# A change to a kernel

A Trainium2 kernel in Tile. Each change is traced through the code before it is run; then its result is given, and at the end why.

## The inputs

From the reference program:

~~~python
D_MODEL = 1024
BATCH = 1
SEQ = 512
DEPTH = 1
PLE_DIM = 256
D_FF = 4 * D_MODEL
EPS = 1e-6
RET_HEADS = 4
RET_DK = 128
RET_DV = 256
RET_CHUNK = 128
RET_QK = RET_HEADS * RET_DK
RET_V = RET_HEADS * RET_DV
ATT_PATTERNS = ((128, 1), (512, 4), (2048, 16))
N_GROUPS = len(ATT_PATTERNS)
ATT_HEADS = 4
ATT_HD = 128
ATT_W = ATT_HEADS * ATT_HD
ROPE_THETA = 10000.0
N_BRANCH = 2
IN_SIZES = (RET_QK, RET_QK, RET_V, RET_V,
            N_GROUPS * ATT_W, N_GROUPS * ATT_W, N_GROUPS * ATT_W,
            N_BRANCH * D_MODEL)
D_IN = int(sum(IN_SIZES))
IN_OFFSETS = tuple(int(o) for o in np.cumsum(IN_SIZES)[:-1])
kernel_name = "hybrid_gated_retention_dilated_attn_block"
_drawn_inputs = setup_inputs
def setup_inputs(seed: int = 0) -> dict:
    key = jax.random.key(seed)
    ks = jax.random.split(key, 20)
    f32 = jnp.float32
    def nrm(k, shape, scale):
        return jax.random.normal(k, shape, f32) * scale
    def gain(k, shape):
        return 1.0 + 0.02 * jax.random.normal(k, shape, f32)
    return {
        "x": nrm(ks[0], (BATCH, SEQ, D_MODEL), 1.0),
        "p": nrm(ks[1], (DEPTH, BATCH, SEQ, PLE_DIM), 1.0),
        "w_in": nrm(ks[2], (DEPTH, D_MODEL, D_IN), D_MODEL ** -0.5),
        "b_gate": nrm(ks[3], (DEPTH, N_BRANCH * D_MODEL), 0.01),
        "g_mix": gain(ks[4], (DEPTH, D_MODEL)),
        "q_gain": gain(ks[5], (DEPTH, N_GROUPS, ATT_HD)),
        "k_gain": gain(ks[6], (DEPTH, N_GROUPS, ATT_HD)),
        "ret_gn": gain(ks[7], (DEPTH, RET_V)),
        "w_ret_out": nrm(ks[8], (DEPTH, RET_V, D_MODEL), RET_V ** -0.5),
        "w_att_out": nrm(ks[9], (DEPTH, ATT_W, D_MODEL), ATT_W ** -0.5),
        "w_o": nrm(ks[10], (DEPTH, D_MODEL, D_MODEL), D_MODEL ** -0.5),
        "g_mlp": gain(ks[11], (DEPTH, D_MODEL)),
        "w_up": nrm(ks[12], (DEPTH, D_MODEL, D_FF), D_MODEL ** -0.5),
        "w_down": nrm(ks[13], (DEPTH, D_FF, D_MODEL), D_FF ** -0.5),
        "g_ple": gain(ks[14], (DEPTH, D_MODEL)),
        "w_ple_proj": nrm(ks[15], (DEPTH, PLE_DIM, D_MODEL), PLE_DIM ** -0.5),
        "w_ple_gate": nrm(ks[16], (DEPTH, D_MODEL, D_MODEL), D_MODEL ** -0.5),
    }
def setup_inputs(seed=0):
    import zlib
    import numpy as np
    out = dict(_drawn_inputs(seed))
    spreads = {}
    factors = {'b_gate': 28.29,
     'g_mix': 4.202,
     'q_gain': 39.781,
     'k_gain': 39.525,
     'ret_gn': 21.755,
     'g_mlp': 12.223,
     'g_ple': 200.0,
     'p': 8.0,
     'w_ple_proj': 8.0,
     'w_ple_gate': 8.0}
    for name, (base, spread) in spreads.items():
        noise = np.random.default_rng([zlib.crc32(name.encode()), seed]).standard_normal(out[name].shape)
        drawn = base * np.exp(spread * noise) if base else spread * noise
        out[name] = __import__('jax').numpy.asarray(drawn.astype(out[name].dtype))
    for name, factor in factors.items():
        out[name] = (out[name] * factor).astype(out[name].dtype)
    return out
~~~

## The kernel

This version passes the check below. Parts that the changes do not touch are left out, as marked.

~~~python
from contextlib import ExitStack
import numpy as np
import concourse.bacc as bacc
import concourse.bass as bass
import concourse.tile as tile
from concourse import mybir
from concourse.bass_utils import run_bass_kernel_spmd
from concourse.masks import make_identity
F32 = mybir.dt.float32
F32R = mybir.dt.float32r
AF = mybir.ActivationFunctionType
ALU = mybir.AluOpType
AX = mybir.AxisListType
P = 128
S = 512
D = 1024
NT = S // P
KD = D // P
DFF = 4 * D
NF = DFF // 512
H = 4
HD = 128
NG = 3
DIL = 4
EPS = 1e-6
SCALE = HD ** -0.5
NEG = -3.0e38
WARM = 7
GG = (2, 4)
RQ, RK, RV, RG = 0, 512, 1024, 2048
AQ, AK, AV = 3072, 4608, 6144
GR, GA = 7680, 8704
def shape_constants():
    f = np.float32
    pos = np.arange(S, dtype=f)
    lin = np.arange(64, dtype=f) * f(1 / 63)
    ret = (1 / (10000.0 ** lin.astype(np.float64)).astype(f)).astype(f)
    rope = np.power(10000.0, (-np.arange(0, HD, 2, dtype=f) / f(HD)).astype(np.float64)).astype(f)
    cst = np.zeros((2, S, 2, HD), f)
    for n, fr in enumerate((rope, ret)):
        ang = (pos[:, None] * fr[None]).astype(np.float64)
        c, s = np.cos(ang).astype(f), np.sin(ang).astype(f)
        cst[n, :, 0] = np.concatenate([c, c], 1)
        cst[n, :, 1] = np.concatenate([-s, s], 1)
    i, j = np.arange(P)[:, None], np.arange(P)[None]
    mask = np.full((P, 4 * P), NEG, f)
    mask[:, 0:P][j >= i] = 0.0
    mask[:, P : 2 * P][j <= i] = 0.0
    mask[:, 2 * P : 3 * P][j <= i] = 0.0
    mask[:, 3 * P :][(j <= i) & ((i - j) % 4 == 0)] = 0.0
    log_g = np.log1p(-np.exp2(-5.0 - np.arange(H, dtype=np.float64)))
    dec = np.zeros((P, 2 * H + 1, P), f)
    for h in range(H):
        dec[:, h] = np.where(i <= j, np.exp(log_g[h] * np.maximum(j - i, 0)) * HD ** -0.5, 0.0)
        dec[:, H + h] = np.exp(log_g[h] * (j + 1))
        dec[:, 2 * H, h] = np.exp(log_g[h] * (P - 1 - i[:, 0])) * HD ** -0.5
    return {"c_rot": cst.reshape(2 * S, 2 * HD), "c_mask": mask, "c_dec": dec.reshape(P, -1)}
CHUNK_DECAY = [float(np.exp(P * np.log1p(-np.exp2(-5.0 - h)))) for h in range(H)]
def R(ap):
    return ap.bitcast(F32R)
class Block:
    def __init__(self, ctx, tc, a):
        self.tc, self.nc, self.a = tc, tc.nc, a
        pool = lambda n, b, **k: ctx.enter_context(tc.tile_pool(name=n, bufs=b, **k))
        self.const = pool("const", 1)
        self.wraw = pool("wraw", 6)
        self.wsp = pool("wsp", 4)
        self.bigp = pool("bigp", 16)
        self.tmpp = pool("tmpp", 12)
        self.tabp = pool("tabp", 4)
        self.sm = pool("sm", 8)
        self.psg = pool("psg", 4, space=bass.MemoryType.PSUM)
        self.psa = pool("psa", 4, space=bass.MemoryType.PSUM)
        self.dram = pool("dram", 1, space=bass.MemoryType.DRAM)
        self.n = 0
        self.ev = 0
        self.clock = 0
        self.queue = []
        self.done = set()
        self.pinned = False
        self.hook = None
        self.differences = {}
        self.plan, self.raws, self.loaded, self.used = [], [], [], 0
    def later(self, lag, fn, key=None):
        self.queue.append((self.clock + lag, fn, key))
    def pop(self, i):
        _, fn, key = self.queue.pop(i)
        fn()
        if key is not None:
            self.done.add(key)
    def tick(self):
        self.clock += 1
        for i, (ready, _, _) in enumerate(self.queue):
            if ready <= self.clock:
                self.pop(i)
                return
    def force(self, key):
        while key not in self.done:
            self.pop(0)
    def nm(self, s):
        self.n += 1
        return f"{s}{self.n}"
    def big(self, s="b"):
        return self.bigp.tile([P, 4, 512], F32, tag="big", name=self.nm(s))
    def tmp(self, s="t"):
        return self.tmpp.tile([P, 512], F32, tag="tmp", name=self.nm(s))
    def small(self, w, s="s"):
        return self.sm.tile([P, w], F32, tag=f"sm{w}", name=self.nm(s))
    def bank(self, s="pa"):
        return self.psa.tile([P, 512], F32, tag="psa", name=self.nm(s))
    def gbank(self, s="pg"):
        return self.psg.tile([P, 512], F32, tag="psg", name=self.nm(s))
    def evac(self, out, in_, scale=None):
        self.ev ^= 1
        if self.ev:
            self.nc.scalar.activation(out, in_, AF.Copy, **({} if scale is None else {"scale": scale}))
        elif scale is not None:
            self.nc.vector.tensor_scalar(out, in_, scale, None, op0=ALU.mult)
        else:
            self.nc.vector.tensor_copy(out, in_)
    AHEAD = 2
    def plan_rows(self, w, c0, nk, r0=0, g0=None):
        for u in range(nk // 2):
            self.plan.append((w[r0 + 256 * u : r0 + 256 * (u + 1), c0 : c0 + 512], None if g0 is None else g0 + 2 * u))
    def plan_seven(self, w, r0):
        q = lambda i, j, u: w[r0 + 512 * i + 256 * u : r0 + 512 * i + 256 * (u + 1), 512 * j : 512 * (j + 1)]
        n = len(self.plan)
        for u in range(2):
            self.plan.append(((q(1, 0, u), q(0, 0, u)), None))
            self.plan.append(((q(0, 1, u), q(1, 1, u)), None))
            self.plan.append((q(1, 1, u), None))
        for u in range(2):
            self.plan.append((q(0, 0, u), None))
        self.differences[n + 7] = [(n + 6 + u, n + 2 + 3 * u) for u in range(2)]
        for u in range(2):
            self.plan.append(((None, n + 6 + u, n + 2 + 3 * u), None))
        for u in range(2):
            self.plan.append(((q(1, 0, u), q(1, 1, u)), None))
        for u in range(2):
            self.plan.append(((q(0, 0, u), q(0, 1, u)), None))
    def plan_cols(self, w, c0, nk):
        for u in range(nk // 4):
            self.plan.append((w[512 * u : 512 * (u + 1), c0 : c0 + 256], None))
    def fetch(self, n):
        while len(self.raws) < min(len(self.plan), n):
            src, g0 = self.plan[len(self.raws)]
            add = None
            if isinstance(src, tuple):
                src, add = src[0], src[1:]
            if src is None:
                self.raws.append((self.raws[add[0]][0], add[1]))
                continue
            raw = self.wraw.tile([P, 1024], F32, tag="raw", name=self.nm("raw"))
            k = src.shape[0] // P
            raw = raw.rearrange("p (k n) -> p k n", k=k)
            rows = lambda v: v.rearrange("(k p) n -> p k n", p=P)
            self.nc.sync.dma_start(raw, rows(src))
            if add is not None:
                self.nc.gpsimd.dma_start(raw, rows(add[0]), accum_op=ALU.add)
            self.raws.append((raw, g0))
    def ahead(self, n):
        while len(self.loaded) < min(len(self.plan), self.used + n):
            i = len(self.loaded)
            self.fetch(i + 1)
            raw, g0 = self.raws[i]
            src = self.plan[i][0]
            if isinstance(src, tuple) and src[0] is None:
                g0 = None
            self.loaded.append(self.split_unit(raw, g0))
            for v, w in self.differences.get(i, ()):
                self.nc.vector.tensor_tensor(self.raws[v][0], self.raws[v][0], self.raws[w][0], op=ALU.subtract)
    def units(self, n):
        self.ahead(n + (0 if self.pinned else self.AHEAD))
        out = self.loaded[self.used : self.used + n]
        self.used += n
        return out
    def split_unit(self, raw, g0):
        nc = self.nc
        k = raw.shape[1]
        hi = self.wsp.tile([P, 1024], F32, tag="whi", name=self.nm("whi")).rearrange("p (k n) -> p k n", k=k)
        lo = self.wsp.tile([P, 1024], F32, tag="wlo", name=self.nm("wlo")).rearrange("p (k n) -> p k n", k=k)
# ... lines 182 to 191 left out
        else:
            for i in range(k):
                g = self.gcol[:, g0 + i : g0 + i + 1]
                self.pin(nc.scalar.activation(R(hi[:, i]), raw[:, i], AF.Copy, scale=g))
                nc.vector.scalar_tensor_tensor(R(lo[:, i]), raw[:, i], g, hi[:, i], op0=ALU.mult, op1=ALU.subtract)
        return R(hi), R(lo)
    def mm3(self, ps, sh, sl, mh, ml, first, last, more=False):
        t = self.nc.tensor
        t.matmul(ps, sh, mh, start=first, stop=False, skip_group_check=more)
        t.matmul(ps, sh, ml, start=False, stop=False, skip_group_check=more)
        t.matmul(ps, sl, mh, start=False, stop=last, skip_group_check=more)
    def rows_gemm(self, act, nk, consume, perm=False, group=2, need=None, halves=False, bank=None):
        banks = [None] * NT
        nu = nk // 2
        for u0 in range(0, nu, group):
            us = self.units(min(group, nu - u0))
            for t in range(NT):
                if need is not None:
                    need(t, u0)
                if u0 == 0:
                    banks[t] = (bank or self.gbank)()
                cols = [slice(0, 512)] if not (halves and t == NT - 1) else [slice(0, 256), slice(256, 512)]
                for c in cols:
                    if c.start:
                        banks[t] = self.gbank()
                    for u, (wh, wl) in enumerate(us):
                        for k in range(2):
                            kk = 2 * (u0 + u) + k
                            sh, sl = self.stat(act, kk, t, perm)
                            self.mm3(banks[t][:, c], sh, sl, wh[:, k, c], wl[:, k, c], kk == 0, kk == nk - 1)
                        if u0 + u < nu - 1:
                            self.tick()
                    if u0 + len(us) == nu:
                        if len(cols) > 1:
                            consume(t, banks[t], c)
                        else:
                            consume(t, banks[t])
                        self.tick()
    def stat(self, act, k, t, perm):
        out = []
        for part in act:
            c = part[k // 4][:, k % 4]
            out.append(R(c.rearrange("p (l r) -> p r l", r=DIL)[:, t] if perm else c[:, t * P : (t + 1) * P]))
        return out
    def cols_gemm(self, act, nk, consume):
        banks = [self.gbank(), self.gbank()]
        nu = nk // 4
        us = self.units(nu)
        for n in range(2):
            for u, (wh, wl) in enumerate(us):
                for k in range(4):
                    kk = 4 * u + k
                    c = slice(n * P, (n + 1) * P)
                    self.mm3(banks[n], wh[:, k, c], wl[:, k, c],
                             R(act[0][kk // 4][:, kk % 4]), R(act[1][kk // 4][:, kk % 4]),
                             kk == 0, kk == nk - 1)
                    if kk == nk - 1:
                        consume(n, banks[n])
                    if k % 2:
                        self.tick()
    def pin(self, ins):
        if self.pinned:
            self.tc.keep_in_program_order(ins)
    def rstd(self, ss, w, count):
        v, r = self.small(w, "v"), self.small(w, "r")
        self.nc.vector.tensor_scalar(v, ss, 1.0 / count, EPS, op0=ALU.mult, op1=ALU.add)
        self.nc.gpsimd.tensor_tensor(r, v, self.mhalf[:, :w], op=ALU.pow)
        return r
    def split_T(self, src, t, gcol, c, dst, bank=None):
        nc = self.nc
        for part in src:
# ... lines 263 to 266 left out
            for k in range(n):
# ... lines 268 to 273 left out
                nc.scalar.activation(R(hi), i, AF.Copy, scale=g)
                nc.vector.scalar_tensor_tensor(R(lo), i, g, hi, op0=ALU.mult, op1=ALU.subtract)
            if gcol is None:
                pv = ps.rearrange("p (k t) -> p k t", k=4)
# ... lines 278 to 281 left out
    def norm_T(self, x, t, goff, dst, key, lag):
        nc = self.nc
        ss = self.small(2, "ss")
        for h in range(2):
            j = self.tmp("j")
            self.pin(nc.scalar.activation(j, x[:, h * 512 : (h + 1) * 512], AF.Square, accum_out=ss[:, h : h + 1]))
        s1 = self.small(1, "s1")
        nc.vector.tensor_tensor(s1, ss[:, 0:1], ss[:, 1:2], op=ALU.add)
        r = self.rstd(s1, 1, D)
        for h in range(2):
            y = self.tmp("y")
            nc.vector.tensor_scalar(y, x[:, h * 512 : (h + 1) * 512], r, None, op0=ALU.mult)
            gain = None if goff is None else lambda k: self.gcol[:, goff + k : goff + k + 1]
            self.later(lag, lambda y=y, h=h: self.split_T([y], t, gain, 4 * h, dst), (key, t, h))
    def gain_row(self, name):
        out = []
        for h in range(2):
            g = self.a[name][0]
            t = self.tabp.tile([P, 512], F32, tag="tab", name=self.nm("gr"))
            self.nc.sync.dma_start(t, bass.AP(tensor=g.tensor, offset=g.offset + 512 * h, ap=[[0, P], [1, 512]]))
            out.append(t)
        return out
    def gain_T(self, x, t, h, gain, dst, key, lag, bank=None):
        y = x[:, h * 512 : (h + 1) * 512]
        if gain is not None:
            y = self.tmp("y")
            self.nc.vector.tensor_tensor(y, x[:, h * 512 : (h + 1) * 512], gain[h], op=ALU.mult)
        self.later(lag, lambda: self.split_T([y], t, None, 4 * h, dst, bank), (key, t, h))
    def mean_squares(self, x, v):
        nc = self.nc
        ss = self.small(2, "ss")
        for h in range(2):
            j = self.tmp("j")
            nc.scalar.activation(j, x[:, h * 512 : (h + 1) * 512], AF.Square, accum_out=ss[:, h : h + 1])
        s1 = self.small(1, "s1")
        nc.vector.tensor_tensor(s1, ss[:, 0:1], ss[:, 1:2], op=ALU.add)
        nc.vector.tensor_scalar(v, s1, 1.0 / D, EPS, op0=ALU.mult, op1=ALU.add)
    def new_act(self, nbig, s):
        return ([self.big(s + "h") for _ in range(nbig)], [self.big(s + "l") for _ in range(nbig)])
    def setup(self):
        nc, a = self.nc, self.a
        self.gcol = self.const.tile([P, 40], F32, name="gcol")
        xr = [self.big("xr") for _ in range(2)]
        self.x_cols = [xr[k // 4][:, k % 4] for k in range(KD)]
        for u in range(KD // 2):
            src, _ = self.plan[u]
            raw = self.wraw.tile([P, 1024], F32, tag="raw", name=self.nm("raw")).rearrange("p (k n) -> p k n", k=2)
# ... lines 329 to 344 left out
        self.ident = self.const.tile([P, P], F32, name="ident")
# ... lines 346 to 352 left out
        self.mhalf = self.const.tile([P, H], F32, name="mhalf")
        nc.gpsimd.memset(self.mhalf, -0.5)
    def load_tables(self):
        nc, a = self.nc, self.a
        self.rot_c = self.big("rotc")
        rc = self.rot_c.rearrange("p (s u) (v e) -> p s (u v) e", s=2, v=2)
        self.rc = rc
        self.mg = self.big("mg")
        self.mask = self.mg[:, 0]
        self.gains = self.mg.rearrange("p a b -> p (a b)")[:, 512:].rearrange("p (g n e) -> p g n e", g=NG, n=4)
        self.rot_rows(0)
        self.gain_rows(0, 1)
    def rot_rows(self, s):
        self.nc.sync.dma_start(self.rc[:, s], self.a["c_rot"][s * S : (s + 1) * S].rearrange("(t p) e -> p t e", p=P))
    def gain_rows(self, g0, g1):
        g, w = self.a["rot_gains"], 4 * HD
        self.nc.sync.dma_start(self.gains[:, g0:g1].rearrange("p g n e -> p (g n e)"),
                               bass.AP(tensor=g.tensor, offset=g.offset + w * g0, ap=[[0, P], [1, w * (g1 - g0)]]))
    def load_rest(self):
        self.nc.sync.dma_start(self.mask, self.a["c_mask"])
        self.gain_rows(1, NG)
        self.rot_rows(1)
    def first_panel(self, consume, tables):
        nc = self.nc
        self.hT = self.new_act(2, "h")
        us = []
        def split_x(k):
            g = self.gcol[:, k : k + 1]
            h, l = (part[k // 4][:, k % 4] for part in self.hT)
            self.pin(nc.scalar.activation(R(h), self.x_cols[k], AF.Copy, scale=g))
            nc.vector.scalar_tensor_tensor(R(l), self.x_cols[k], g, h, op0=ALU.mult, op1=ALU.subtract)
# ... lines 384 to 390 left out
        def part(t, k):
            wh, wl = us[k // 2]
            sh, sl = self.stat(self.hT, k, t, False)
            self.mm3(banks[t], sh, sl, wh[:, k % 2], wl[:, k % 2], k == 0, k == KD - 1)
# ... lines 395 to 416 left out
    def embed_load(self):
        self.pT = self.big("pT")
        self.p_raw = self.big("praw")[:, 0:2]
        self.nc.sync.dma_start(self.p_raw, self.a["p_cols"].rearrange("(k p) t -> p k t", p=P))
    def embed_split(self):
        nc, pT, raw = self.nc, self.pT, self.p_raw
        hi, lo = pT[:, 0:2], pT[:, 2:4]
        nc.scalar.activation(R(hi), raw, AF.Copy)
        nc.vector.tensor_tensor(R(lo), raw, hi, op=ALU.subtract)
    def embed(self):
        nc = self.nc
        hi, lo = self.pT[:, 0:2], self.pT[:, 2:4]
        self.pp_dram = self.dram.tile([S, D], F32, name="pp_dram", tag="pp_dram")
        for half in range(2):
            def store(t, ps):
                o = self.tmp("pp")
                self.evac(o, ps)
                nc.sync.dma_start(self.pp_dram[t * P : (t + 1) * P, 512 * half : 512 * (half + 1)], o)
            self.rows_gemm(([hi], [lo]), 2, store, bank=self.bank)
    def token_squares(self):
        nc = self.nc
        ss = self.ss_x = self.small(NT, "ss")
        for t in range(NT):
            j = self.big("j").rearrange("p a b -> p (a b)")[:, :D] if t == 0 else j
            self.tc.keep_in_program_order(
                nc.scalar.activation(j, self.x_tiles[t], AF.Square, accum_out=ss[:, t : t + 1]))
    def token_factors(self):
        nc, ss = self.nc, self.ss_x
        v = self.small(NT, "v")
        self.r = self.const.tile([P, NT], F32, name="r")
        nc.vector.tensor_scalar(v, ss, 1.0 / D, EPS, op0=ALU.mult, op1=ALU.add)
        self.floor = self.const.tile([P, NT], F32, name="floor")
        nc.vector.tensor_scalar(self.floor, v, EPS, None, op0=ALU.mult)
        nc.gpsimd.tensor_tensor(self.r, v, self.mhalf[:, :NT], op=ALU.pow)
        d = self.r_dram = self.dram.tile([S, 1], F32, name="r_dram", tag="r_dram")
        nc.sync.dma_start(d.rearrange("(t p) c -> p (t c)", p=P), self.r)
        self.r_perm = self.const.tile([P, NT], F32, name="r_perm")
        nc.sync.dma_start(self.r_perm, d.rearrange("(l r) c -> l (r c)", r=DIL))
    def spread_factors(self):
        self.r_free = self.tabp.tile([P, S], F32, tag="tab", name="r_free")
        self.nc.sync.dma_start(self.r_free, self.r_dram.rearrange("t c -> c t").to_broadcast([P, S]))
    def rotate(self, zn, C, Sn):
        nc = self.nc
        t1, t2, o = self.tmp("ro"), self.tmp("ro"), self.tmp("ro")
        v4 = lambda ap: ap.rearrange("p (h e) -> p h e", h=H)
        bc = lambda ap, w: ap.unsqueeze(1).to_broadcast([P, H, w])
        nc.vector.tensor_tensor(v4(t1), v4(zn), bc(C, HD), op=ALU.mult)
        for half in range(2):
            o0, i0 = half * 64, 64 - half * 64
            nc.vector.tensor_tensor(v4(t2)[:, :, o0 : o0 + 64], v4(zn)[:, :, i0 : i0 + 64],
                                    bc(Sn[:, o0 : o0 + 64], 64), op=ALU.mult)
        nc.vector.tensor_tensor(o, t1, t2, op=ALU.add)
        return o
    def heads_T(self, rots, perm, lag):
        out = self.big("hT")
        def head(h):
            ps = self.bank("ph")
            for t in range(NT):
                self.nc.tensor.transpose(ps[:, t * P : (t + 1) * P], rots[t][:, h * HD : (h + 1) * HD], self.ident)
            if perm:
                self.evac(out[:, h].rearrange("p (r l) -> p r l", r=DIL), ps.rearrange("p (l r) -> p r l", r=DIL))
            else:
                self.evac(out[:, h], ps)
        for h in range(H):
            self.later(lag, lambda h=h: head(h))
        return out
    def tables(self, g, n):
        C = self.tabp.tile([P, NT, HD], F32, tag="tab", name=self.nm("C"))
        Sn = self.tabp.tile([P, NT, HD], F32, tag="tab", name=self.nm("S"))
        for o, part, gi in ((C, 0, 2 * n), (Sn, 1, 2 * n + 1)):
            ins = self.nc.vector.tensor_tensor(
                o, self.rc[:, 0, :, part * HD : (part + 1) * HD],
                self.gains[:, g, gi].unsqueeze(1).to_broadcast([P, NT, HD]), op=ALU.mult)
            if g == 0:
                self.tc.keep_in_program_order(ins)
        return C, Sn
    def att_proj(self, g, n):
        nc = self.nc
        lazy = g == 0 and n == 0
        tabs = [] if lazy else [self.tables(g, n)]
        rots, factors = [], []
        def consume(t, ps):
            ss, v, r = self.small(H, "ss"), self.small(H, "v"), self.small(H, "r")
            j = self.tmp("j")
            for h in range(H):
                c = slice(h * HD, (h + 1) * HD)
                nc.scalar.activation(j[:, c], ps[:, c], AF.Square, accum_out=ss[:, h : h + 1])
            C, Sn = tabs[0]
            rots.append(self.rotate(ps, C[:, t], Sn[:, t]))
            if lazy and t == 0:
                self.token_factors()
            nc.vector.tensor_scalar(v, ss, 1.0 / HD, self.floor[:, t : t + 1], op0=ALU.mult, op1=ALU.add)
            nc.gpsimd.tensor_tensor(r, v, self.mhalf[:, :H], op=ALU.pow)
            if t:
                scale(t - 1)
            factors.append(r)
            if t == NT - 1:
                scale(t)
        def scale(t):
            o = rots[t].rearrange("p (h e) -> p h e", h=H)
            nc.vector.tensor_tensor(o, o, factors[t].unsqueeze(2).to_broadcast([P, H, HD]), op=ALU.mult)
        if lazy:
            self.first_panel(consume, lambda: tabs.append(self.tables(g, n)))
        else:
            self.rows_gemm(self.hT, KD, consume)
        return self.heads_T(rots, g > 0, 16 if lazy else 12)
    def v_proj(self, perm):
        v = self.big("v")
        r = self.r_perm if perm else self.r
        self.rows_gemm(self.hT, KD, lambda t, ps: self.evac(v[:, t], ps, r[:, t : t + 1]), perm=perm)
        return v
    def softmax(self, sc, w, nh, mask, m, l):
        nc = self.nc
        s, e = self.tmp("sm"), self.tmp("se")
        sv = s[:, : nh * w].rearrange("p (h e) -> p h e", h=nh)
        nc.vector.tensor_tensor(sv, sc[:, : nh * w].rearrange("p (h e) -> p h e", h=nh),
                                mask.unsqueeze(1).to_broadcast([P, nh, w]), op=ALU.add)
        nc.vector.tensor_reduce(m, sv, axis=AX.X, op=ALU.max)
        nb = self.small(nh, "nb")
        nc.vector.tensor_scalar(nb, m, -SCALE, None, op0=ALU.mult)
        for h in range(nh):
            c = slice(h * w, (h + 1) * w)
            nc.scalar.activation(e[:, c], s[:, c], AF.Exp, bias=nb[:, h : h + 1], scale=SCALE,
                                 accum_out=l[:, h : h + 1])
        return e
    def transpose4(self, e):
        ps = self.bank("pe")
        for k in range(4):
            self.nc.tensor.transpose(ps[:, k * P : (k + 1) * P], e[:, k * P : (k + 1) * P], self.ident)
        pT = self.tmp("pT")
        self.evac(pT, ps)
        return pT
    def attention(self, g):
        nc = self.nc
        if g == 0:
            with self.tc.manual_schedule(engines={nc.scalar.engine, nc.vector.engine}):
                qT = self.att_proj(g, 0)
                self.load_rest()
                kT = self.att_proj(g, 1)
        else:
            qT, kT = self.att_proj(g, 0), self.att_proj(g, 1)
        v = self.v_proj(g > 0)
        oT = self.big("oT")
        st = self.const.tile([P, NT, 2, H], F32, name=f"st{g}")
        def scores(r):
# ... lines 562 to 565 left out
            if not wide:
                sc = self.bank("sc")
                for h in range(H):
                    nc.tensor.matmul(sc[:, h * P : (h + 1) * P], qT[:, h, rs], kT[:, h, rs], start=True, stop=True)
                es.append(self.softmax(sc, P, H, self.mask[:, 128 * (g + 1) : 128 * (g + 2)], m, l))
            else:
                for hp in range(2):
                    sc = self.bank("sc")
                    for h in range(2):
                        nc.tensor.matmul(sc[:, h * 256 : (h + 1) * 256], qT[:, 2 * hp + h, rs],
                                         kT[:, 2 * hp + h, (r - 1) * P : (r + 1) * P], start=True, stop=True)
                    hs = slice(2 * hp, 2 * hp + 2)
                    es.append(self.softmax(sc, 256, 2, self.mask[:, 0:256], m[:, hs], l[:, hs]))
            for e in es:
                self.later(8, lambda e=e: pTs.append(self.transpose4(e)))
            self.later(15, lambda: values(r, wide, pTs), ("att", g, r))
        def values(r, wide, pTs):
            po = self.bank("po")
            for h in range(H):
# ... lines 585 to 589 left out
                for b, (vt, pt) in enumerate(blocks):
                    nc.tensor.matmul(po[:, h * P : (h + 1) * P], v[:, vt, h * HD : (h + 1) * HD], pt,
                                     start=b == 0, stop=b == len(blocks) - 1)
            pv = po.rearrange("p (h i) -> p h i", h=H)
# ... lines 594 to 598 left out
        for r in range(NT):
            self.later(2, lambda r=r: scores(r))
        return oT, st
    def to_strided(self, st):
        nc = self.nc
        d = self.dram.tile([S, 2 * H], F32, name="st_dram", tag="st_dram")
        nc.sync.dma_start(d.rearrange("(a u) c -> u a c", u=P), st.rearrange("p a k h -> p a (k h)"))
        out = self.const.tile([P, NT, 2, H], F32, name="st0p")
        nc.sync.dma_start(out.rearrange("p r k h -> p (r k h)"), d.rearrange("(l r) c -> l (r c)", r=DIL))
        return out
    def merge(self, groups, oh, ol):
        nc = self.nc
        groups[0] = (groups[0][0], self.to_strided(groups[0][1]))
        t3 = lambda s: self.sm.tile([P, NT, H], F32, tag="sm16", name=self.nm(s))
# ... lines 613 to 619 left out
        for g in range(NG):
            d, e, w = t3("d"), t3("e"), t3("w")
            nc.vector.tensor_tensor(d, ms[g], M2, op=ALU.subtract)
            nc.scalar.activation(e, d, AF.Exp, scale=SCALE)
            nc.vector.tensor_tensor(w, e, ls[g], op=ALU.mult)
            es.append(e)
            if den is None:
                den = w
            else:
                n = t3("n")
                nc.vector.tensor_tensor(n, den, w, op=ALU.add)
                den = n
        inv = t3("inv")
        nc.vector.reciprocal(inv, den)
        cs = []
        for g in range(NG):
            c = t3("c")
            nc.vector.tensor_tensor(c, es[g], inv, op=ALU.mult)
            cs.append(c)
        wide = self.tmp("cw")[:, : NG * H * NT]
        for g in range(NG):
            nc.vector.tensor_copy(wide[:, g * H * NT : (g + 1) * H * NT].rearrange("p (h r) -> p r h", h=H), cs[g])
        ps = self.bank("pc")
        nc.tensor.transpose(ps[: NG * H * NT, :P], wide, self.ident)
        turned = self.tmp("ct")[: NG * H * NT, :P]
        nc.scalar.activation(turned, ps[: NG * H * NT, :P], AF.Copy)
        cd = self.dram.tile([NG * H, S], F32, name="c_dram", tag="c_dram")
        nc.sync.dma_start(cd.rearrange("a (r l) -> (a r) l", r=DIL), turned)
        accs, spread = [None] * H, {}
        nat = lambda ap: ap.rearrange("p (l r) -> p r l", r=DIL)
        def load(h, g):
            c = spread[h, g] = self.tmp("cb")
            nc.sync.dma_start(c, cd[g * H + h : g * H + h + 1].to_broadcast([P, S]))
        def weigh(h, g):
            self.force(("att", g, NT - 1))
            t = self.tmp("mt")
            nc.vector.tensor_tensor(t, groups[g][0][:, h], spread.pop((h, g)), op=ALU.mult)
            if g == 0:
                accs[h] = t
                return
            n = self.tmp("mt")
            nc.vector.tensor_tensor(n, accs[h], t, op=ALU.add)
            accs[h] = n
            if g == NG - 1:
                av = n.rearrange("p (r l) -> p r l", r=DIL)
                nc.scalar.activation(R(nat(oh[:, h])), av, AF.Copy)
                nc.vector.tensor_tensor(R(nat(ol[:, h])), av, nat(oh[:, h]), op=ALU.subtract)
        items = [(h, g) for h in range(H) for g in range(NG)]
        for i, (h, g) in enumerate(items):
            if i == 0:
                for p in items[:3]:
                    self.later(4, lambda p=p: load(*p))
            def step(i=i, h=h, g=g):
                weigh(h, g)
                if i + 3 < len(items):
                    load(*items[i + 3])
            self.later(8, step, ("O", h, g))
    def ret_proj(self, extra=None):
        rots = []
        def consume(t, ps):
            z = self.tmp("rz")
            self.nc.scalar.activation(z, ps, AF.Copy, scale=self.r[:, t : t + 1])
            rots.append(self.rotate(z, self.rc[:, 1, t, :HD], self.rc[:, 1, t, HD:]))
            if extra is not None:
                extra(t, rots[t])
        self.rows_gemm(self.hT, KD, consume)
        return self.heads_T(rots, False, 9)
    def retention(self):
        nc = self.nc
        v4 = lambda ap: ap.rearrange("p (h e) -> p h e", h=H)
        inner = self.tabp.tile([P, H, P], F32, tag="tab", name="inner")
        qdec = self.tabp.tile([P, H, P], F32, tag="tab", name="qdec")
        kdec = self.const.tile([P, H], F32, name="kdec")
        for t, o in ((inner, 0), (qdec, H * P)):
            nc.sync.dma_start(t.rearrange("p h e -> p (h e)"), self.a["c_dec"][:, o : o + H * P])
        nc.sync.dma_start(kdec, self.a["c_dec"][:, 2 * H * P : 2 * H * P + H])
        kd, qd = self.big("kd"), self.big("qd")
        def decayed(t, k):
            if t < NT - 1:
                nc.vector.tensor_tensor(v4(kd[:, t]), v4(k), kdec.unsqueeze(2).to_broadcast([P, H, HD]), op=ALU.mult)
        qT = self.ret_proj()
        for h in range(H):
            def cross(h=h):
                v = lambda t: t[:, h, P:].rearrange("p (n i) -> p n i", i=P)
                nc.vector.tensor_tensor(v(qd), v(qT), qdec[:, h].unsqueeze(1).to_broadcast([P, NT - 1, P]), op=ALU.mult)
            self.later(8, cross)
        kT = self.ret_proj(decayed)
        A = ([], [])
        for pr in range(2):
            v = self.v_proj(False)
            G = self.big("G")
            def consume(t, ps):
                s = self.tmp("sg")
                r = self.r[:, t : t + 1]
                nc.scalar.activation(s, ps, AF.Sigmoid, scale=r)
                nc.vector.scalar_tensor_tensor(G[:, t], ps, r, s, op0=ALU.mult, op1=ALU.mult)
            self.rows_gemm(self.hT, KD, consume)
            for part in A:
                part.append(self.big("A"))
            for hh in range(2):
                self.ret_head(2 * pr + hh, (qT, kT, qd, kd), v, G, inner, A)
        return A
    def ret_head(self, h, qk, v, G, inner, A):
        nc = self.nc
        qT, kT, qd, kd = qk
        c = slice((h % 2) * 256, (h % 2) * 256 + 256)
        hs = slice(h * HD, (h + 1) * HD)
        sT, st = [], []
        def scores():
            sc = self.bank("rs")
            for n in range(NT):
                i = slice(n * P, (n + 1) * P)
                nc.tensor.matmul(sc[:, i], kT[:, h, i], qT[:, h, i], start=True, stop=True)
            t = self.tmp("rsT")
            v4 = lambda ap: ap.rearrange("p (n i) -> p n i", n=NT)
            nc.vector.tensor_tensor(v4(t), v4(sc), inner[:, h].unsqueeze(1).to_broadcast([P, NT, P]), op=ALU.mult)
            sT.append(t)
        def state(n):
            ps = self.bank("kv")[:, :256]
            nc.tensor.matmul(ps, kd[:, n, hs], v[:, n, c], start=True, stop=True)
            s = self.tmp("st")[:, :256]
            if n == 0:
                nc.scalar.activation(s, ps, AF.Copy)
            else:
                nc.vector.scalar_tensor_tensor(s, st[-1], CHUNK_DECAY[h], ps, op0=ALU.mult, op1=ALU.add)
            st.append(s)
        def values(i):
            y = self.bank("ry")[:, :256]
            ss = self.small(1, "ss")
            r = slice(i * P, (i + 1) * P)
            nc.tensor.matmul(y, sT[0][:, r], v[:, i, c], start=True, stop=i == 0)
            if i:
                nc.tensor.matmul(y, qd[:, h, r], st[i - 1], start=False, stop=True)
            At = self.tmp("At")
            nc.scalar.activation(At[:, 256:], y, AF.Square, accum_out=ss)
            r = self.rstd(ss, 1, 256)
            nc.vector.scalar_tensor_tensor(At[:, :256], y, r, G[:, i, c], op0=ALU.mult, op1=ALU.mult)
            self.later(3, lambda: self.split_T([At[:, :256]], i, lambda k: self.gcol[:, 8 + k : 9 + k], 2 * h, A),
                       ("A", h, i))
        self.later(0, scores)
        for n in range(NT - 1):
            self.later(0, lambda n=n: state(n))
        for i in range(NT):
            self.later(2, lambda i=i: values(i))
    def load_x(self):
        xb = [self.big("x1") for _ in range(2)]
        self.xs = [xb[t // 2].rearrange("p (t c) n -> p t (c n)", t=2)[:, t % 2] for t in range(NT)]
        for t in range(NT):
            self.nc.sync.dma_start(self.xs[t], self.a["x"][0, t * P : (t + 1) * P])
    def mix(self, A, O):
        nc = self.nc
        U, Z = [[None] * 4, [None] * 4], {}
        self.spread_factors()
        for pair in ((0, 2), (1, 3)):
            parts = {}
            for br, act, nk, bo in (("a", O, H, 24), ("r", A, KD, 16)):
                if pair[0] and br == "r":
                    self.load_x()
                for cc in pair:
                    sg = []
                    def gate(n, ps):
                        s = self.tmp("gs")
                        b = bo + 2 * cc + n
                        nc.vector.tensor_tensor(s, ps, self.r_free, op=ALU.mult)
                        nc.scalar.activation(s, s, AF.Sigmoid, bias=self.gcol[:, b : b + 1])
                        sg.append(s)
                    def branch(n, ps):
                        t = self.tmp("gt")
                        nc.vector.tensor_tensor(t, sg[n], ps, op=ALU.mult)
                        kk = 2 * cc + n
                        if br == "a":
                            parts[kk] = t
                            return
                        j = kk % 4
                        if kk < 4:
                            m = self.tmp("gm")
                            nc.gpsimd.tensor_tensor(m, t, parts[kk], op=ALU.add)
                            z = self.big("z").rearrange("p a (b t) -> p (a b) t", b=2)
                            nc.scalar.activation(z[:, 1], m[:, :256], AF.Copy)
                            Z[j] = z, m[:, 256:]
                        else:
                            z, a21 = Z.pop(j)
                            v = lambda ap: ap.rearrange("p (h t) -> p h t", h=2)
                            nc.vector.tensor_tensor(z[:, 0:8:7], v(t), v(parts[kk]), op=ALU.add)
                            for part, n in zip(U, ("uh", "ul")):
                                part[j] = self.big(n)
                            self.seven_left(z, a21, U, j)
                    self.cols_gemm(self.hT, KD, gate)
                    for h in range(H):
                        if br == "a":
                            self.force(("O", h, NG - 1))
                        else:
                            for i in range(NT):
                                self.force(("A", h, i))
                    self.cols_gemm(act, nk, branch)
        return U
    def plan_mix(self):
        for pair in ((0, 2), (1, 3)):
            for gate, w, nk in ((GA, self.a["w_att_out"][0], H), (GR, self.a["w_ret_out"][0], KD)):
                for cc in pair:
                    self.plan_cols(self.w_in, gate + 256 * cc, KD)
                    self.plan_cols(w, 256 * cc, nk)
    def seven_left(self, z, a21, U, j):
        nc = self.nc
        sub = lambda o, x, y: nc.vector.tensor_tensor(o, x, y, op=ALU.subtract)
        sub(z[:, 2], z[:, 1], z[:, 0])
        sub(z[:, 3:5], z[:, 0:2], z[:, 7:8].to_broadcast([P, 2, 256]))
        sub(z[:, 5], a21, z[:, 7])
        sub(z[:, 6], a21, z[:, 1])
        w = lambda t: t.rearrange("p a b -> p (a b)")[:, : 7 * 256]
        hi, lo, src = w(U[0][j]), w(U[1][j]), z[:, 1:8].rearrange("p a b -> p (a b)")
        nc.scalar.activation(R(hi), src, AF.Copy)
        nc.vector.tensor_tensor(R(lo), src, hi, op=ALU.subtract)
    def seven_gemm(self, U, xs, f, ready):
        nc = self.nc
        LEFT = {1: 3, 2: 4, 3: 0, 4: 6, 5: 1, 6: 5, 7: 2}
        banks = {}
        def product(m, bank, u, first, last):
            (wh, wl), = self.units(1)
            for p in range(2):
                if first and m != 1:
                    banks[bank, p] = self.gbank() if m in (3, 4) else self.bank("pb")
                ps = banks[bank, p]
                for k in range(2):
                    kk = 2 * u + k
                    c = slice(LEFT[m] * 256 + p * P, LEFT[m] * 256 + (p + 1) * P)
                    sh, sl = (R(U[i][kk].rearrange("p a b -> p (a b)")[:, c]) for i in range(2))
                    self.mm3(ps, sh, sl, wh[:, k], wl[:, k], first and k == 0, last and k == 1, m != bank)
                self.tick()
        X = lambda i, j, p: xs[2 * i + p][:, 512 * j : 512 * (j + 1)]
        def acc(i, j, p, v, sign=0):
            t, x = 2 * i + p, X(i, j, p)
            c = sign * NT + t
            nc.vector.scalar_tensor_tensor(x, v, f[:, c : c + 1], x, op0=ALU.mult, op1=ALU.add)
        def done(i, j, p):
            if ready is not None:
                ready(2 * i + p, j, banks.get((1, p)))
# ... lines 857 to 862 left out
        for p in range(2):
            t = self.tmp("m4")
            nc.scalar.activation(t, banks[4, p], AF.Copy)
            m4.append(t)
# ... lines 867 to 877 left out
        for p in range(2):
            nc.vector.tensor_tensor(m4[p], m4[p], banks[1, p], op=ALU.add)
            acc(0, 0, p, m4[p])
            acc(1, 1, p, m4[p])
# ... lines 882 to 892 left out
    def tail(self, mx):
# ... lines 894 to 898 left out
        v2 = self.const.tile([P, NT], F32, name="v2")
        f2 = self.const.tile([P, 2 * NT], F32, name="f2")
        r3 = self.const.tile([P, NT], F32, name="r3")
        one = self.const.tile([P, 2 * NT], F32, name="one")
# ... lines 903 to 905 left out
        def ready(t, j, free):
            late = (t < 2) == (j == 0)
            if not h2:
                h2.extend(self.new_act(2, "h2"))
            self.gain_T(xs[t], t, j, g2, h2, "h2", 2 * j if late else 1 + t // 2,
                        None if late else (lambda s: free) if t < 2 else self.gbank)
            left[t] -= 1
            if not left[t]:
                self.later(9, lambda: self.mean_squares(xs[t], v2[:, t : t + 1]), ("v2", t))
            if (t, j) == (3, 0):
                self.embed_split()
        with self.tc.manual_schedule(engines={nc.scalar.engine, nc.vector.engine}):
# ... lines 918 to 922 left out
            nc.vector.reciprocal(f2[:, :NT], v2)
            nc.vector.tensor_scalar(f2[:, NT:], f2[:, :NT], -1.0, None, op0=ALU.mult)
        h3 = None
        for f in range(NF // 2):
            U = [[self.big("uh") for _ in range(4)], [self.big("ul") for _ in range(4)]]
            Z = {}
            def act(b, j, ps):
                r = self.tmp("ur")
                nc.scalar.activation(r, ps, AF.Relu)
                if b == 0:
                    z = self.big("z").rearrange("p a (b t) -> p (a b) t", b=2)
                    a21 = self.tmp("a21")[:, :256]
                    Z[j] = z, a21
                    nc.scalar.activation(z[:, 1], r[:, :256], AF.Square)
# ... lines 937 to 941 left out
            for jj in range(2):
                for b in range(2):
                    self.cols_gemm(h2, KD, lambda n, ps: act(b, 2 * jj + n, ps))
            ready = None
            if f == NF // 2 - 1:
                h3 = self.new_act(2, "h3")
                halves = [0] * NT
                def ready(t, j, free):
                    late = (t < 2) == (j == 0)
                    self.gain_T(xs[t], t, j, None, h3, "h3", 0 if late else 1 + t // 2,
                                None if late else (lambda s: free) if t < 2 else self.gbank)
                    halves[t] += 1
                    if halves[t] == 2:
                        self.later(3, lambda: factor(t))
                def factor(t):
                    v = self.small(1, "v")
                    self.mean_squares(xs[t], v)
                    nc.gpsimd.tensor_tensor(r3[:, t : t + 1], v, self.mhalf[:, :1], op=ALU.pow)
            if f == NF // 2 - 1:
                order = self.tc.manual_schedule(engines={nc.scalar.engine, nc.vector.engine})
                order.__enter__()
                self.AHEAD = 3
            self.seven_gemm(U, xs, f2, ready)
        pp = [self.big("pp") for _ in range(2)]
        for half in range(2):
            nc.sync.dma_start(pp[half], self.pp_dram[:, 512 * half : 512 * (half + 1)].rearrange(
                "(t p) n -> p t n", p=P))
        out = self.a["out"][0]
        for half in range(2):
            def need(t, u0):
                self.force(("h3", t, 0 if u0 < 2 and half == 0 else 1))
            def fin(t, ps, i=slice(0, 512)):
                s, o = self.tmp("fs"), self.tmp("fo")
                c = slice(half * 512 + i.start, half * 512 + i.stop)
                nc.scalar.activation(s[:, i], ps[:, i], AF.Sigmoid, scale=r3[:, t : t + 1])
                nc.vector.tensor_tensor(o[:, i], s[:, i], pp[half][:, t, i], op=ALU.mult)
                nc.vector.tensor_tensor(s[:, i], o[:, i], xs[t][:, c], op=ALU.add)
                nc.sync.dma_start(out[t * P : (t + 1) * P, c], s[:, i])
            self.rows_gemm(h3, KD, fin, need=need, group=GG[half], halves=half == 1)
        order.__exit__(None, None, None)
    def make_plan(self):
        a, w = self.a, self.w_in
        for g in range(NG):
            for c in (AQ, AK, AV):
                self.plan_rows(w, c + 512 * g, KD)
        for c in (RQ, RK, RV, RG, RV + 512, RG + 512):
            self.plan_rows(w, c, KD)
        self.plan_mix()
        self.plan_seven(a["w_o"][0], 0)
        for half in range(2):
            self.plan_rows(a["w_ple_proj"][0], 512 * half, 2)
        for f in range(NF // 2):
            for jj in range(2):
                for b in range(2):
                    self.plan_cols(a["w_up"][0], 512 * (2 * f + b) + 256 * jj, KD)
            self.plan_seven(a["w_down"][0], 1024 * f)
        for half in range(2):
            self.plan_rows(a["w_ple_gate"][0], 512 * half, KD, g0=32)
    def run(self):
        self.w_in = self.a["w_in"][0]
        self.make_plan()
        self.setup()
        groups = []
        for g in range(NG):
            groups.append(self.attention(g))
        oh, ol = self.big("oh"), self.big("ol")
        self.later(12, lambda: self.merge(groups, oh, ol))
        A = self.retention()
        mx = self.mix(A, ([oh], [ol]))
        self.tail(mx)
        assert self.used == len(self.plan) and not self.queue
_INS = ["x", "w_in", "g_mlp", "w_ret_out", "w_att_out", "w_o", "w_up", "w_down", "w_ple_proj", "w_ple_gate"]
def kernel(**inputs):
    nc = bacc.Bacc("TRN2", target_bir_lowering=False, num_devices=1, dynamic_dma_scratch_size=4096)
    data = {n: np.ascontiguousarray(inputs[n]) for n in _INS}
    data.update(shape_constants())
    qk = []
    for n in ("q_gain", "k_gain"):
        g = inputs[n][0].reshape(NG, 2, HD // 2)
        qk += [g.reshape(NG, HD), g[:, ::-1].reshape(NG, HD)]
    data["rot_gains"] = np.ascontiguousarray(np.stack(qk, 1).reshape(1, -1))
    data["x_cols"] = np.ascontiguousarray(inputs["x"][0].T)
    data["p_cols"] = np.ascontiguousarray(inputs["p"][0, 0].T)
    data["vec_cols"] = np.ascontiguousarray(np.concatenate(
        [inputs[n][0] for n in ("g_mix", "ret_gn", "b_gate", "g_ple")]).reshape(-1, P).T)
    arrays, aps = {}, {}
    for n, v in data.items():
        arrays[f"in_{n}"] = v
        aps[n] = nc.dram_tensor(f"in_{n}", v.shape, mybir.dt.from_np(v.dtype), kind="ExternalInput").ap()
    aps["out"] = nc.dram_tensor("out_0", (1, S, D), F32, kind="ExternalOutput").ap()
# ... lines 1032 to 1034 left out
    r = run_bass_kernel_spmd(nc, [arrays], core_ids=[0])
    return r.results[0]["out_0"]
~~~

## The check

Each version is built for the chip and then run in the instruction-level simulator with its race detector on. The run must end, and the outputs must be finite and agree with the reference within bounds. A version can fail by a data race, a semaphore race, a deadlock, NaN or inf, wrong values, a read of memory that it has not written, or a refusal by the build. The simulator fills memory that was never written with NaN and refuses most reads of bytes that still belong to an earlier tile. Tile gives a tile its slot at its first write; tiles of one tag take their slots in the order in which the code first writes them, while other ready work may be reordered; a deadlock over slots is found when the kernel is built.

## Change 1, to the kernel above

~~~diff
--- before.py
+++ after.py
@@ -54,7 +54,8 @@
         dec[:, h] = np.where(i <= j, np.exp(log_g[h] * np.maximum(j - i, 0)) * HD ** -0.5, 0.0)
         dec[:, H + h] = np.exp(log_g[h] * (j + 1))
         dec[:, 2 * H, h] = np.exp(log_g[h] * (P - 1 - i[:, 0])) * HD ** -0.5
-    return {"c_rot": cst.reshape(2 * S, 2 * HD), "c_mask": mask, "c_dec": dec.reshape(P, -1)}
+    turned = np.ascontiguousarray(cst[1].transpose(1, 2, 0)).reshape(2 * HD, S)
+    return {"c_rot": cst.reshape(2 * S, 2 * HD), "c_turn": turned, "c_mask": mask, "c_dec": dec.reshape(P, -1)}
 CHUNK_DECAY = [float(np.exp(P * np.log1p(-np.exp2(-5.0 - h)))) for h in range(H)]
 def R(ap):
     return ap.bitcast(F32R)
@@ -684,6 +685,21 @@
                 extra(t, rots[t])
         self.rows_gemm(self.hT, KD, consume)
         return self.heads_T(rots, False, 9)
+    def ret_cols(self):
+        nc = self.nc
+        tab = self.rc[:, 0].rearrange("p u e -> p (u e)").rearrange("p (c t) -> p c t", c=2)
+        nc.sync.dma_start(tab, self.a["c_turn"].rearrange("(c p) t -> p c t", c=2))
+        nc.vector.tensor_tensor(tab, tab, self.r_free.unsqueeze(1).to_broadcast([P, 2, S]), op=ALU.mult)
+        out = self.big("qT")
+        def consume(h, ps):
+            t = self.tmp("ro")
+            nc.vector.tensor_tensor(out[:, h], ps, tab[:, 0], op=ALU.mult)
+            for o, i in ((0, 64), (64, 0)):
+                nc.vector.tensor_tensor(t[o : o + 64], ps[i : i + 64], tab[o : o + 64, 1], op=ALU.mult)
+            nc.vector.tensor_tensor(out[:, h], out[:, h], t, op=ALU.add)
+        for c in range(2):
+            self.cols_gemm(self.hT, KD, lambda n, ps: consume(2 * c + n, ps))
+        return out
     def retention(self):
         nc = self.nc
         v4 = lambda ap: ap.rearrange("p (h e) -> p h e", h=H)
@@ -693,16 +709,16 @@
         for t, o in ((inner, 0), (qdec, H * P)):
             nc.sync.dma_start(t.rearrange("p h e -> p (h e)"), self.a["c_dec"][:, o : o + H * P])
         nc.sync.dma_start(kdec, self.a["c_dec"][:, 2 * H * P : 2 * H * P + H])
+        self.spread_factors()
         kd, qd = self.big("kd"), self.big("qd")
         def decayed(t, k):
             if t < NT - 1:
                 nc.vector.tensor_tensor(v4(kd[:, t]), v4(k), kdec.unsqueeze(2).to_broadcast([P, H, HD]), op=ALU.mult)
-        qT = self.ret_proj()
+        qT = self.ret_cols()
         for h in range(H):
-            def cross(h=h):
-                v = lambda t: t[:, h, P:].rearrange("p (n i) -> p n i", i=P)
-                nc.vector.tensor_tensor(v(qd), v(qT), qdec[:, h].unsqueeze(1).to_broadcast([P, NT - 1, P]), op=ALU.mult)
-            self.later(8, cross)
+            v = lambda t: t[:, h, P:].rearrange("p (n i) -> p n i", i=P)
+            self.later(1, lambda h=h, v=v: nc.vector.tensor_tensor(
+                v(qd), v(qT), qdec[:, h].unsqueeze(1).to_broadcast([P, NT - 1, P]), op=ALU.mult))
         kT = self.ret_proj(decayed)
         A = ([], [])
         for pr in range(2):
@@ -769,7 +785,6 @@
     def mix(self, A, O):
         nc = self.nc
         U, Z = [[None] * 4, [None] * 4], {}
-        self.spread_factors()
         for pair in ((0, 2), (1, 3)):
             parts = {}
             for br, act, nk, bo in (("a", O, H, 24), ("r", A, KD, 16)):
@@ -984,7 +999,9 @@
         for g in range(NG):
             for c in (AQ, AK, AV):
                 self.plan_rows(w, c + 512 * g, KD)
-        for c in (RQ, RK, RV, RG, RV + 512, RG + 512):
+        for c in range(2):
+            self.plan_cols(w, RQ + 256 * c, KD)
+        for c in (RK, RV, RG, RV + 512, RG + 512):
             self.plan_rows(w, c, KD)
         self.plan_mix()
         self.plan_seven(a["w_o"][0], 0)
~~~

### Trace

1. The diff, hunk by hunk.
- `shape_constants` adds `c_turn`, built from `cst[1]` ([512, 2, 128]) as a [256, 512] array.
- New `ret_cols`: view `tab` over `self.rc[:, 0]` (tile `rotc`, tag `big`), a DMA into it, a Vector multiply by `self.r_free`, a `big` tile `qT`, one `tmp` per head, PSUM tiles of `psg` through `cols_gemm`.
- `retention`: `spread_factors()` moves here (tag `tab`); `qT` comes from `ret_cols`; `cross(h=h)` with lag 8 becomes a lambda with lag 1, and its view helper `v` moves out into the loop body.
- `mix`: loses `spread_factors()`.
- `make_plan`: RQ goes from `plan_rows` to two `plan_cols`.

2. Names and shapes of `c_turn`. `data.update(shape_constants())` and the loop over `data` create `aps["c_turn"]`, so `self.a["c_turn"]` exists. `transpose(1, 2, 0)` gives [2, 128, 512]; rows 0-127 are cos per head dimension, rows 128-255 the signed sin. `"(c p) t -> p c t"` with c=2 gives [128, 2, 512]. `rc[:, 0]` is [128, 4, 256] with steps 256 and 1, which merges to 1024 and splits to [128, 2, 512]. The shapes match.

3. Is the rope half of `rotc` still needed when the DMA overwrites it? Its readers are in `tables`: `self.rc[:, 0, :, part * HD : (part + 1) * HD]`. `tables` is called directly in `att_proj` (and by `first_panel` for the first projection); the last call is for g=2, n=1, before `retention`. The K projection of retention reads `self.rc[:, 1, t, :HD]`, the other half. Tile orders the DMA after those reads and before the in-place multiply.

4. `r_free`. `spread_factors` reads `self.r_dram`, written in `token_factors` during the first projection. Tag `tab` has 4 slots; the first writes run C, Sn of (2,0), C, Sn of (2,1), then `inner`, `qdec`, `r_free`. By then the tables of g=2 have no remaining readers beyond projections already traced, so three slots come free. `mix` still reads `self.r_free`, set earlier now. `gain_row` later needs two slots in the same order as before. No cycle over slots appears here.

5. The weight plan. `plan_cols(w, RQ + 256 * c, KD)` adds 8 // 4 = 2 units of [512, 256], for c = 0 and 1: four units, as `plan_rows` added 8 // 2 = 4. `cols_gemm(self.hT, KD, ...)` calls `units(2)` twice. `split_unit` sees k=4 with 1024 elements, the form that `mix` uses. The counts agree.

6. The arithmetic in `consume`. `cols_gemm` bank n holds 128 columns (one head) by 512 tokens; h = 2c + n runs 0, 1, 2, 3, and `c` is read at once inside the loop trip, so it is current. out = ps·cos·r + swapped ps·(signed sin)·r. For o=0, i=64: `t[0:64]` = `ps[64:128]` times `tab[0:64, 1]`. That is what `rotate` computes for `half` 0: `zn` at 64.. times `Sn[:, 0:64]`.

7. Are operands at different start partitions legal? `ps[64:128]` is in PSUM, `tab[0:64, 1]` in SBUF: one SBUF tensor input. The Trainium skill, on the Vector engine, makes the quadrant comparison (NCC_IBIR297, and the hang clause) one between SBUF inputs. With one such input neither applies. It also allows at most one PSUM tensor input, and each instruction here has one. The final add has `out[:, h]` and `t`, both SBUF from partition 0.

8. PSUM. `cols_gemm` takes two `gbank()` tiles per call; `psg` has four. All readers are Vector, and Tile serializes the bank against TensorE. Nothing open.

9. Ticks. A `rows_gemm` of nk=8 makes 16 ticks; a `cols_gemm` of nk=8 makes 2·2·2 = 8, so two make 16. The queue pace through Q is unchanged. With the clock counted from the start of `retention`: scores at ticks 2-5, `merge` at 12, `values` of g=2 from 17. `qT` is first written before the `oT` of g=2; at that time the `big` tiles alive are about hT 4, rotc, mg, two oT, q, k, v, which is 11, so a twelfth and thirteenth fit in 16.

10. The decay of Q. New lines:
`for h in range(H):`
`    v = lambda t: t[:, h, P:].rearrange(...)`
`    self.later(1, lambda h=h, v=v: nc.vector.tensor_tensor(v(qd), v(qT), qdec[:, h]...))`
Which `h` does `v` read? The outer lambda binds its own `h` by default argument, but `v` has only the parameter `t`; its `h` is the local variable of `retention`. In the old code `v` was defined inside `cross(h=h)`, so it took the bound one.

11. When do these lambdas run? `later` only appends; nothing in the loop calls `tick`, `force` or `pop`. The loop ends with `h` = 3. The first tick comes in `self.ret_proj(decayed)`. `retention` assigns `h` nowhere else: the later loops use `pr` and `hh`, and the `h` in `heads_T` and `ret_head` are locals of other functions. So at the call:
- item 0: writes `qd[:, 3, 128:]` from `qT[:, 3, 128:]` times `qdec[:, 0]`;
- item 1: the same place, times `qdec[:, 1]`;
- item 2: the same, times `qdec[:, 2]`;
- item 3: the same, times `qdec[:, 3]`, which leaves head 3 right.
`qd[:, 0]`, `qd[:, 1]` and `qd[:, 2]` receive no write.

12. Who reads them? In `ret_head(0, ...)`, `values(1)` runs `nc.tensor.matmul(y, qd[:, h, r], st[i - 1], start=False, stop=True)` with h=0, r = 128:256. Is there any other writer of `qd`? It is created by `self.big("qd")` and appears only in `v(qd)` and in this matmul. The fresh tile has no memset. So the matmul reads 128 columns that `qd` never wrote.

13. What do the bytes hold? `bigp` has 16 slots, and before `qd` the code has written more than 16 `big` tiles: xr 2, hT 4, rotc, mg, j, and q, k, v, oT for the groups, 11 or 12 more by then. The slot may therefore hold an earlier tile, whose bytes the simulator refuses to serve; if the slot was fresh the bytes are NaN from never-written memory. Either is a read of memory that this tile did not write.

14. The remaining place: lag 1 against lag 8. The items stand behind the twelve merge steps in the list and run before the K heads, well ahead of `values`, so the order itself is good. The left-out lines of `values` belong to `attention`, not to `ret_head`, and do not bear on this.

15. Weighing. The layout change, the reuse of `rotc` and the partition shift all close. The late-bound `h` in `v` does not: it holds on every schedule, and three of four heads of `qd` stay unwritten when head 0's `values(1)` multiplies them. A NaN further on, or wrong numbers, would come only after that read. The forecast is a failure by a read of unwritten or stale memory.

Verdict before the run: it reads memory that it has not written, or goes out of bounds (chance of passing: 2 in 100).

### Result

The version read memory that it had not written, or went out of bounds.

~~~text
RuntimeError: Attempt to read data for sbuf tensor qd459_2226 (id: 386) accessed memory that's potentially conflicting with
  - hT378_1810 (line 105, 
~~~

## Trying a fix

Steps 10 to 13 found this fault. The message names `qd459_2226`, the `big` tile of `retention`, whose heads 0 to 2 the late-bound `h` of `v` leaves unwritten; `hT378_1810` is the earlier tile in the same bytes. The message is cut after line 105, the allocation in `big`.

~~~diff
--- before.py
+++ after.py
@@ -717,5 +717,5 @@
         qT = self.ret_cols()
         for h in range(H):
-            v = lambda t: t[:, h, P:].rearrange("p (n i) -> p n i", i=P)
+            v = lambda t, h=h: t[:, h, P:].rearrange("p (n i) -> p n i", i=P)
             self.later(1, lambda h=h, v=v: nc.vector.tensor_tensor(
                 v(qd), v(qT), qdec[:, h].unsqueeze(1).to_broadcast([P, NT - 1, P]), op=ALU.mult))
~~~

With `h` bound when `v` is made, the four items write columns 128 to 511 of heads 0 to 3, all that `values` reads from `qd`. No tile, slot or tick is added. The risk is a second fault that the failed read hid: the reuse of `rotc`, the partition shift in `ret_cols`, or the earlier `r_free` in tag `tab`. The trace closes each of these, and the build already passed. Chance of passing: 85 in 100.

The patched version passed the check.

The passing run bears out that binding `h` in `v` closes the fault, in the simulator; the patched version was not run on a chip. The patch cures it: the four items now fill the slices that `values` reads, with no order added and nothing of the change given up. Defining `v` inside a function that binds `h`, as `cross(h=h)` did, would mend it too. The forecast's hidden-fault risks did not show.

## Why change 1 failed

The rule comes from the code, as Python semantics: a name free in a lambda is looked up when the lambda runs, and a default argument on the outer lambda does not reach into a helper it calls. The kernel before the change was protected because `v` was defined inside `cross(h=h)` and so took the bound value.

A chip would be harmed too. By the code, matmuls for heads 0 to 2 would multiply old bytes into `y` and give wrong outputs (not run).

The trace in hindsight. Steps 10 to 12 decided it, and they hold. Recounted, these hold as well: 16 ticks per `rows_gemm`, 8 per `cols_gemm`, four units either way, and 11 live `big` tiles.

Step 13 left open whether the slot was fresh or stale; the message settles stale. The patched version's pass supports steps 2 to 9 in the simulator only, the reuse of `rotc` and the partition-shifted multiply among them; no run tested those hunks alone. In step 4 the remark on `gain_row` rested on left-out lines of `tail`.

To carry over. When a deferred closure is rewritten with default arguments, check every helper it calls for a loop variable left free, and list which slices of the destination get written before the first read.
